# A change to a kernel

A Trainium2 kernel in raw Bass. Each change is traced through the code before it is run; then its result is given, and at the end why.

## The inputs

From the reference program:

~~~python
D_MODEL = 1024
BATCH = 1
SEQ = 1024
DEPTH = 2
DEC_BATCH = 8
DEC_SEQ = 8
PAST_LEN = 1024
PAGE_SIZE = 128
H_A = 4
DH_A = D_MODEL // 8
W_A = H_A * DH_A
CHUNK_A = 64
DH = 64
ROT_DIM = DH // 4
ROPE_THETA = 500000.0
BLK = 128
DIL_WINDOWS = (128, 512, 2048)
DIL_RATES = (1, 4, 16)
N_DIL = 3
H_B = D_MODEL // (2 * DH)
W_B = H_B * DH
H_C = D_MODEL // DH
KV_C = 2
WIN_C = 128
D_FF = 4 * D_MODEL
N_AB = (DEPTH + 1) // 2
N_C = DEPTH // 2
ALPHA = (2.0 * DEPTH) ** 0.25
BETA = (8.0 * DEPTH) ** -0.25
LN_EPS = 1e-5
IN_AB = 4 * W_A + 2 * H_A + 3 * N_DIL * W_B
OUT_AB = W_A + W_B
IN_C = (H_C + 2 * KV_C) * DH
OUT_C = H_C * DH
kernel_name = 'hybrid_mlstm_dilated_swa_decoder_step'
_drawn_inputs = setup_inputs
def setup_inputs(seed: int = 0) -> dict:
    key = jax.random.key(seed)
    ks = jax.random.split(key, 24)
    def nrm(k, shape, scale):
        return jax.random.normal(k, shape, jnp.float32) * scale
    b_gate = jnp.concatenate([nrm(ks[10], (N_AB, H_A), 0.1),
                              jnp.linspace(3.0, 6.0, H_A, dtype=jnp.float32)[None, :] + nrm(ks[11], (N_AB, H_A), 0.1)], axis=-1)
    return {
        'x_prompt': nrm(ks[0], (BATCH, SEQ, D_MODEL), 1.0),
        'x_sample': nrm(ks[1], (DEC_BATCH, DEC_SEQ, D_MODEL), 1.0),
        'state_mlstm_C': nrm(ks[2], (N_AB, DEC_BATCH, H_A, DH_A, DH_A), DH_A ** -0.5),
        'state_mlstm_n': nrm(ks[3], (N_AB, DEC_BATCH, H_A, DH_A), 0.5),
        'state_mlstm_m': nrm(ks[4], (N_AB, DEC_BATCH, H_A), 1.0),
        'cache_dil1_kv': nrm(ks[5], (N_AB, DEC_BATCH, min(DIL_WINDOWS[0], PAST_LEN), 2, H_B, DH), 1.0),
        'cache_dil2_kv': nrm(ks[6], (N_AB, DEC_BATCH, min(DIL_WINDOWS[1], PAST_LEN), 2, H_B, DH), 1.0),
        'cache_dil3_kv': nrm(ks[7], (N_AB, DEC_BATCH, min(DIL_WINDOWS[2], PAST_LEN), 2, H_B, DH), 1.0),
        'cache_swa_kv': nrm(ks[8], (N_C, DEC_BATCH, min(WIN_C, PAST_LEN), 2, KV_C, DH), 1.0),
        'w_in_ab': nrm(ks[9], (N_AB, D_MODEL, IN_AB), D_MODEL ** -0.5),
        'b_gate_ab': b_gate,
        'w_out_ab': nrm(ks[12], (N_AB, OUT_AB, D_MODEL), BETA * OUT_AB ** -0.5),
        'w_in_c': nrm(ks[13], (N_C, D_MODEL, IN_C), D_MODEL ** -0.5),
        'sinks_c': nrm(ks[14], (N_C, H_C), 0.5),
        'w_out_c': nrm(ks[15], (N_C, OUT_C, D_MODEL), BETA * OUT_C ** -0.5),
        'ln1_g': 1.0 + nrm(ks[16], (DEPTH, D_MODEL), 0.05),
        'ln1_b': nrm(ks[17], (DEPTH, D_MODEL), 0.02),
        'ln2_g': 1.0 + nrm(ks[18], (DEPTH, D_MODEL), 0.05),
        'ln2_b': nrm(ks[19], (DEPTH, D_MODEL), 0.02),
        'w_up': nrm(ks[20], (DEPTH, D_MODEL, D_FF), D_MODEL ** -0.5),
        'w_down': nrm(ks[21], (DEPTH, D_FF, D_MODEL), BETA * D_FF ** -0.5),
    }
def setup_inputs(seed=0):
    import zlib
    import numpy as np
    out = dict(_drawn_inputs(seed))
    spreads = {}
    factors = {'sinks_c': 8.0}
    for name, (base, spread) in spreads.items():
        noise = np.random.default_rng([zlib.crc32(name.encode()), seed]).standard_normal(out[name].shape)
        drawn = base * np.exp(spread * noise) if base else spread * noise
        out[name] = __import__('jax').numpy.asarray(drawn.astype(out[name].dtype))
    for name, factor in factors.items():
        out[name] = (out[name] * factor).astype(out[name].dtype)
    return out
~~~

## The kernel

This version passes the check below. Parts that the changes do not touch are left out, as marked.

~~~python
import math
from collections import namedtuple
from contextlib import ExitStack
import numpy as np
import concourse.bass as bass
from concourse import mybir
F32 = mybir.dt.float32
F32R = mybir.dt.float32r
ALU = mybir.AluOpType
ACT = mybir.ActivationFunctionType
AX = mybir.AxisListType
P = 128
D = 1024
KT = D // P
SEQ = 1024
NT = SEQ // P
BD, TD = 8, 8
NS = BD * TD
# ... lines 19 to 21 left out
HB, DH = 8, 64
WB = HB * DH
NG = 3
# ... lines 25 to 30 left out
ALPHA = 4.0 ** 0.25
# ... lines 32 to 34 left out
SROW = WB + 2 * HB
IN_AB = 4 * WA + 2 * HA + 3 * NG * WB
QB0 = 4 * WA + 2 * HA
def constants():
# ... lines 39 to 83 left out
    for late in ("m_samp", "halfsel"):
        c[late] = c.pop(late)
    at, cols = {}, 0
# ... lines 87 to 91 left out
CONST, CONST_AT, ROPE, TOKENS = constants()
RESIDENT = CONST_AT["m_samp"][0]
class Count:
    def __init__(self, sem, per=1, credit=0, pre=0):
        self.sem, self.per, self.credit, self.pre = sem, per, credit, pre
# ... lines 97 to 100 left out
class Phase:
    def __init__(self, nc, env):
        self.nc, self.env, self.stack, self.given = nc, env, ExitStack(), []
    def enter_context(self, manager):
        self.given.append(self.stack.enter_context(manager))
        return self.given[-1]
# ... lines 107 to 113 left out
    def release_spent(self):
        if self.env["spent"]:
            self.env["spent"].stack.close()
# ... lines 117 to 119 left out
        self.env["spent"] = self
        return False
# ... lines 122 to 128 stand in the diff
        return [t.rearrange("(n two p) c -> two n p c", two=2, p=P)[par, n_half]]
    if rate == 4:
# ... lines 131 to 158 left out
    def full(self, *key):
        b, before = self.at[key]
        return self.full_sem[b], before + 1
    def free(self, *key):
        b, before = self.at[key]
        return self.free_sem[b], before + 1
    def empty(self, *key):
        b, before = self.at[key]
        return self.free_sem[b], before
@own_semaphores
def attention(nc, env, name, groups, cfg):
# ... lines 170 to 176 left out
    UT = KX // P
    QT = QW // P
    PAIRS = H // 2
    TILES = NT + 1
    N = TILES * len(groups)
# ... lines 182 to 193 left out
    def rows_of(n):
        return P if n % TILES < NT else NS
# ... lines 196 to 232 left out
    with ExitStack() as ctx:
        def sb(nm, shape, dt=F32):
            taken[0] += 4 * math.prod(shape[1:])
            return ctx.enter_context(nc.sbuf_tensor(f"{name}_{nm}", shape, dt))
        def ps(nm):
            return ctx.enter_context(nc.psum_tensor(f"{name}_{nm}", [P, 512], F32))
        def sem(nm):
            return env["sems"].enter_context(nc.semaphore(f"{name}_{nm}"))
# ... lines 241 to 245 left out
        banks = Banks(sem, {"a": 4, "b": 2, "c": 2}, uses())
        x_loaded = [sem(f"x_loaded{i}") for i in range(2)]
# ... lines 248 to 251 left out
        x_hi, x_lo, w_hi, w_lo = sem("x_hi"), sem("x_lo"), sem("w_hi"), sem("w_lo")
        max_ready, exp_done, roped = (sem(nm) for nm in ("max_ready", "exp_done", "roped"))
        sk_ready, sink_done, dve_step, scaled = sem("sk_ready"), sem("sink_done"), sem("dve_step"), sem("scaled")
        follow = cfg["follow"](psum, banks) if cfg["follow"] else None
# ... lines 256 to 258 left out
        prob = sb("prob", [P, H, 2 * P])
        qk = [sb(f"qk{i}", [P, QW + KX]) for i in range(2)]
        v = [sb(f"v{i}", [P, KW]) for i in range(3)]
        kT = [sb(f"kT{i}", [P, UT, P]) for i in range(2)]
# ... lines 263 to 266 left out
        pT = sb("pT", [P, 2 * H, P])
        oT = [sb(f"oT{i}", [P, PAIRS, P]) for i in range(2 if swa else 1)]
        MX = 0 if swa else H * DH
# ... lines 270 to 275 left out
        nmx = sb("nmx", [P, H])
# ... lines 277 to 291 left out
        def bank(*key):
            return psum[banks.at[key][0]]
# ... lines 294 to 303 left out
        def raw_x(n, half):
            src = xn[n % 2] if tiled else bank(n, "x", half)
            src = src.rearrange("p (k t) -> p k t", t=P)
# ... lines 307 to 317 left out
        with nc.Block() as block:
            @block.sync
            def _(sp):
                def load_x(n):
# ... lines 322 to 325 left out
                    src = cfg["x"][i * P:(i + 1) * P, :] if i < NT else cfg["xs"]
# ... lines 327 to 340 left out
                def store_o(n):
# ... lines 342 to 347 left out
                    for src, dst in zip(halves(osb[index(n) % 2][:, 0:width], parts), parts):
                        sp.dma_start(dst, src).then_inc(o_stored[index(n) % 2], 16)
# ... lines 350 to 366 left out
                for n in range(-1, N):
# ... lines 368 to 370 left out
                        store_o(n - 1)
# ... lines 372 to 377 stand in the diff
                        if kv_parts(n + 1):
# ... lines 379 to 381 left out
                    if n + 2 < N:
# ... lines 383 to 389 left out
                    if follow and n == 2:
                        for c in range(2):
                            sp.wait_ge(*lo_count(0, c, 1))
                        for u in range(4):
                            follow["load_w"](sp, u)
                    if n + 1 < N:
                        g, i = (n + 1) // TILES, (n + 1) % TILES
                        if i < NT:
# ... lines 398 to 403 stand in the diff
                            for c in range(2):
                                sp.wait_ge(*lo_count(g, 1 + c, 1))
                                cfg["load_chunk"](sp, g + 1, c, staged(g + 1, c))
                        if i == 1 and g + 1 == len(groups) and cfg["prefetch"]:
# ... lines 408 to 415 left out
                for slot in range(2):
                    if kv_count(N, 2, slot):
                        sp.wait_ge(kv_stored[slot], kv_count(N, 2, slot))
                for slot in range(3):
                    if kv_count(N, 3, slot):
                        sp.wait_ge(kv_stored[2 + slot], kv_count(N, 3, slot))
# ... lines 422 to 621 left out
                def rest_of_weights(g, c):
                    for half, ks in enumerate(halves_of_k):
                        dve.wait_ge(w_hi, hi_count(g, c, half))
                        dve.tensor_tensor(w_part(1, c)[:, ks, :], staged(g, c)[:, ks, :], w_part(0, c)[:, ks, :].bitcast(F32),
                                          ALU.subtract).then_inc(w_lo, 1)
# ... lines 627 to 777 left out
        def sb(nm, shape, dt=F32):
            return ctx.enter_context(nc.sbuf_tensor(f"m_{nm}", shape, dt))
        def sem(nm):
            return env["sems"].enter_context(nc.semaphore(f"m_{nm}"))
# ... lines 782 to 790 left out
        kT = sb("kT", [P, HA, P])
# ... lines 792 to 794 left out
        rows = sb("rows", [P, P])
        ial = sb("ial", [HA, 1])
        ild = sb("ild", [HA, HA])
        cols = sb("cols", [P, P])
# ... lines 799 to 810 left out
        late = ExitStack()
# ... lines 812 to 834 left out
        x_loaded = [sem(f"x_loaded{i}") for i in range(2)]
# ... lines 836 to 838 left out
        w_hi, w_lo, x_hi, x_lo = sem("w_hi"), sem("w_lo"), Count(sem("x_hi"), 2), Count(sem("x_lo"), 2)
# ... lines 840 to 872 left out
        def raw_x(par, half, rows=P):
# ... lines 874 to 1247 left out
                def rest_of_weights(c):
                    for half, ks in enumerate(halves_of_k):
                        dve.wait_ge(w_hi, 2 * c + half + 1)
                        dve.tensor_tensor(w_low[c][:, ks, :], w_raw[c][:, ks, :], w_high[c][:, ks, :].bitcast(F32), ALU.subtract).then_inc(w_lo, 1)
# ... lines 1252 to 1423 left out
        last = dve.bn_stats(t["stats"][0:rows, half, :], y[:, half * 512:(half + 1) * 512])
# ... lines 1425 to 1445 left out
def window_sample_and_projection(nc, env, cfg, prior_psum, prior):
# ... lines 1447 to 1449 left out
    KEYS = P + TD
    HB4 = BD // 2
    NTT = NT + 1
    def rows_of(n):
        return P if n < NT else NS
# ... lines 1455 to 1474 left out
    with ExitStack() as ctx:
        def sb(nm, shape, dt=F32):
            return ctx.enter_context(nc.sbuf_tensor(f"wp_{nm}", shape, dt))
        def sem(nm):
            return env["sems"].enter_context(nc.semaphore(f"wp_{nm}"))
# ... lines 1480 to 1486 left out
        kT = sb("kT", [P, BD, P])
        knT = sb("knT", [P, NS])
        prob = sb("prob", [P, BD, KEYS])
        pn = sb("pn", [P, BD * (NS + TD)])
        mx, nmx, den, sk = (sb(x, [P, BD]) for x in ("mx", "nmx", "den", "sk"))
        sinkc = sb("sinkc", [P, 1])
        pT = sb("pT", [P, BD, P])
# ... lines 1494 to 1497 left out
        wo = [sb(f"wo_{x}", [P, KT, D], F32R) for x in ("hi", "lo")]
# ... lines 1499 to 1503 left out
        banks = Banks(sem, {"t": 2, "y": 2, "k": 2, "s": 2}, uses())
        def bank(*key):
            return psum[banks.at[key][0]]
        def blocks(bank, w=P):
# ... lines 1508 to 1516 left out
        kv_loaded, new_loaded, sink_loaded, gb_loaded, cleared, step = (
            sem(x) for x in ("kv_loaded", "new_loaded", "sink_loaded", "gb_loaded", "cleared", "step"))
        w_loaded = [sem(f"w_loaded{u}") for u in range(4)]
        x_loaded = [sem(f"x_loaded{i}") for i in range(2)]
        m_loaded = [sem(f"m_loaded{i}") for i in range(2)]
        ob_stored, m_hi, m_lo, w_hi, w_lo = (sem(x) for x in ("ob_stored", "m_hi", "m_lo", "w_hi", "w_lo"))
# ... lines 1523 to 1543 left out
        def rest_of_weights(dve, u):
            dve.wait_ge(w_hi, u + 1)
            dve.tensor_tensor(w_unit(wo[1], u), staged(u), w_unit(wo[0], u).bitcast(F32), ALU.subtract).then_inc(w_lo, 1)
# ... lines 1547 to 1563 left out
        def emit(block):
# ... lines 1565 to 1727 left out
            def _(dve):
# ... lines 1729 to 1735 left out
                def queries():
# ... lines 1737 to 1739 left out
                    for a in range(KVC):
                        for two in range(2):
                            src = heads[two * DH:(two + 1) * DH, :, a * G // 2:(a + 1) * G // 2, :]
# ... lines 1743 to 1777 left out
                def norm_tile(n):
# ... lines 1779 to 1782 left out
                    for c in range(2):
                        cs = slice(c * 512, (c + 1) * 512)
# ... lines 1785 to 1802 left out
                dve.wait_ge(gb_loaded, 32)
                for n in range(NTT):
# ... lines 1805 to 1811 left out
                    if n == 4:
# ... lines 1813 to 1824 stand in the diff
    NTT = NT + 1
    def rows_of(n):
        return P if n < NT else NS
# ... lines 1828 to 1845 left out
    with ExitStack() as ctx:
        def sb(nm, shape, dt=F32):
            return ctx.enter_context(nc.sbuf_tensor(f"sp_{nm}", shape, dt))
        def ps(nm):
# ... lines 1850 to 1856 stand in the diff
        after_split = cfg["w"].rearrange("p k n -> p (k n)")
# ... lines 1858 to 1890 stand in the diff
        stored = [sem(f"stored{i}") for i in range(2)]
        w_hi, w_lo, q_ready, max_ready, e_done, m_hi = (
            sem(nm) for nm in ("w_hi", "w_lo", "q_ready", "max_ready", "e_done", "m_hi"))
        delta_ready, exp_done, products, summed, merged = (sem(nm) for nm in ("delta_ready", "exp_done", "products", "summed", "merged"))
# ... lines 1895 to 1900 stand in the diff
                def cache_rows(n, which):
# ... lines 1902 to 1905 left out
                def load_keys(n):
                    for g in (1, 2, 0):
                        cols = slice(BLOCKS[g][0] * WB, (BLOCKS[g][-1] + 1) * WB)
                        sp.dma_start(keys[n % 2][:, cols], cfg["keysT"][n, :, cols]).then_inc(k_loaded[n % 2][g], 16)
                def load_values(n):
# ... lines 1911 to 1915 left out
                    for g in range(NG):
# ... lines 1917 to 1924 stand in the diff
                    else:
                        sp.dma_start(mixt[0:NS, :], cfg["mix"][SEQ:SEQ + NS, :]).then_inc(m_loaded, 16)
                def load_groups(n):
                    for g in range(NG):
                        sp.dma_start(og[:, g, :], cfg["og"][g][n * P:(n + 1) * P, :]).then_inc(og_loaded, 16)
# ... lines 1930 to 1935 left out
                def load_ahead(m):
                    sp.wait_ge(stored[m % 2], 16 * (m // 2 + 1))
                    cfg["load_acc"](sp, m)
# ... lines 1939 to 1951 stand in the diff
                env["sems"].clear_spent(sp)
                for n in range(NTT + 2):
                    if 1 <= n <= BD:
# ... lines 1955 to 1960 stand in the diff
                        sp.wait_ge(*banks.full(BD - 1, "o"))
                        for m in range(6):
                            load_ahead(m)
                            if m == 2:
                                cfg["prefetch"](sp)
# ... lines 1966 to 1980 stand in the diff
                        sp.wait_ge(*banks.full(n, "m", 1))
                        load_mix(n + 1)
# ... lines 1983 to 1990 stand in the diff
                    used, before = banks.empty(*key)
                    if before:
                        pe.wait_ge(used, before)
                    for dst, src in zip(outs, ins):
                        last = pe.transpose(dst, src, ident[0:src.shape[0], 0:src.shape[0]])
                    last.then_inc(banks.full(*key)[0], 1)
                def scores(n):
                    pe.wait_ge(q_ready, n + 1)
# ... lines 1999 to 2005 stand in the diff
                        first, w = BLOCKS[g][0], len(BLOCKS[g]) * P
                        for u in range(PAIRS):
                            last = pe.matmul(bank(n, "s", i)[u * PR:(u + 1) * PR, 0:w], qblk[:, g * PAIRS + u, :],
                                             kT[n % 2][:, first:first + w // P, u, :], start=True, stop=True)
                        if i < 2:
                            last.then_inc(banks.full(n, "s", i)[0], 1)
                    for g in range(NG):
                        for u in range(PAIRS):
                            last = pe.matmul(bank(n, "s", 2)[u * PR:(u + 1) * PR, P + g * TD:P + (g + 1) * TD], qblk[:, g * PAIRS + u, :],
                                             qkT[:, 1, g * PAIRS + u, n * TD:(n + 1) * TD], start=True, stop=True)
                    last.then_inc(banks.full(n, "s", 2)[0], 1)
                def project(n, c):
                    rows = rows_of(n)
# ... lines 2019 to 2025 stand in the diff
                        for k in range(KT):
                            hi, low = (w[:, k, c * 512:(c + 1) * 512] for w in wo)
# ... lines 2028 to 2044 left out
                def mix_transposes(n):
# ... lines 2046 to 2049 left out
                    for half in range(2):
                        cs = [(4 * half + j) * P for j in range(4)]
# ... lines 2052 to 2083 left out
            def prob_out(copy, eng, n, j):
                eng.wait_ge(*banks.full(n, "p", j))
                if j < 2:
                    copy(pT[:, 4 * j:4 * j + 4, :].rearrange("p c r -> p (c r)"), bank(n, "p", j)[:, :]).then_inc(banks.free(n, "p", j)[0], 1)
                    return
                copy(pT[:, 8, :], bank(n, "p", j)[:, 0:P])
                copy(pTn[:, :], bank(n, "p", j)[0:NG * TD, P:2 * P]).then_inc(banks.free(n, "p", j)[0], 1)
            @block.scalar
            def _(act):
                def mix_out(n):
                    rows = rows_of(n)
# ... lines 2095 to 2097 left out
                                       bank(n, "m", half)[:, :].rearrange("p (k t) -> p k t", t=P)[:, :, 0:rows]).then_inc(m_hi, 1)
                def group_weights(n):
# ... lines 2100 to 2118 stand in the diff
                        prob_out(nc.scalar.copy, act, n, 0)
                        prob_out(nc.scalar.copy, act, n, 2)
                    if n < NTT:
                        mix_out(n)
                    if n + 1 < NT:
                        group_weights(n + 1)
            @block.gpsimd
            def _(pool):
                pool.memset(qblk[:, :, :], 0.0).then_inc(zeroed, 1)
                for n in range(NT):
                    if n < NT:
                        pool.wait_ge(products, n + 1)
                        pool.tensor_tensor(part[0][:, :], part[0][:, :], part[1][:, :], ALU.add).then_inc(summed, 1)
                        pool.wait_ge(summed, n + 1)
                        pool.tensor_tensor(mixt[:, WA:D], mixt[:, WA:D], part[0][:, :], ALU.add).then_inc(merged, 1)
            @block.vector
            def _(dve):
# ... lines 2136 to 2166 left out
                def deltas(n):
                    dve.wait_ge(og_loaded, 48 * (n + 1))
                    peak = og[:, :, WB:WB + HB]
                    link(dve.tensor_tensor(top[:, :], peak[:, 0, :], peak[:, 1, :], ALU.max))
                    link(dve.tensor_tensor(top[:, :], top[:, :], peak[:, 2, :], ALU.max))
                    dve.tensor_tensor(dl[:, :, :], peak, top[:, :].rearrange("p (o h) -> p o h", o=1).broadcast_to([P, NG, HB]),
                                      ALU.subtract).then_inc(delta_ready, 1)
# ... lines 2174 to 2187 left out
                def mix_rest(n):
                    rows = rows_of(n)
                    for half in range(2):
                        dve.wait_ge(m_hi, 2 * n + half + 1)
                        ks = slice(4 * half, 4 * half + 4)
                        dst = mT[1][:, ks, :] if rows == P else mT[0][:, ks, NS:2 * NS]
                        dve.tensor_tensor(dst, bank(n, "m", half)[:, :].rearrange("p (k t) -> p k t", t=P)[:, :, 0:rows],
# ... lines 2195 to 2225 stand in the diff
                        for c in range(2):
                            dve.wait_ge(*banks.free(n - 2, "y", c))
                        statistics(dve, link, t, rows_of(n - 2), y[0:rows_of(n - 2), :], ln_ready)
                    if n < NT:
                        merge(n)
                    if n >= 2:
                        if n >= 4:
                            dve.wait_ge(stored[n % 2], 16 * ((n - 2) // 2))
                        if n == 2:
                            dve.wait_ge(gb_loaded, 32)
                        o = yn[n % 2][0:rows_of(n - 2), :]
                        centre_and_gain(dve, t, rows_of(n - 2), y[0:rows_of(n - 2), :], o, gb).then_inc(normed.sem, 1)
                        scale_and_shift(dve, link, t, rows_of(n - 2), rstd_ready, n - 2, o, bb).then_inc(out_ready.sem, 1)
                    if 1 <= n <= NTT:
# ... lines 2240 to 2245 stand in the diff
                        mix_rest(n)
                    if n + 1 < NT:
# ... lines 2248 to 2253 stand in the diff
LN_GROUPS = ((0, 1), (2, 3), (4,), (5, 6), (7,), (8,))
FH = FF // 2
CHUNK = FH // 2
UW = 1024
# ... lines 2258 to 2270 left out
QUADRANTS = ((2, 1), (1, 1), (2, 2), (1, 2))
W_SLOTS, R_SLOTS, B_SLOTS = 5, 4, 3
# ... lines 2273 to 2302 left out
        self.sem, self.at = sem, {}
# ... lines 2304 to 2307 left out
def mlp_tensors(nc, name, order):
# ... lines 2309 to 2318 left out
    with ExitStack() as early:
        for key in order:
            if key[0] in "WR":
                early.enter_context(nc.sbuf_tensor(f"{name}_{key}_front", [P, UW], F32))
                tiles[f"{key}_raw"] = early.enter_context(nc.sbuf_tensor(f"{name}_{key}_raw", [P, UW], F32))
                continue
            for nm in small if key == "small" else [key]:
                early.enter_context(nc.sbuf_tensor(f"{name}_{nm}_room", shapes[nm][0], F32))
    with ExitStack() as late:
        for key in order:
            if key[0] in "WR":
                for x in ("hi", "lo"):
                    tiles[f"{key}_{x}"] = late.enter_context(nc.sbuf_tensor(f"{name}_{key}_{x}", [P, UW], F32R))
                continue
            for nm in small if key == "small" else [key]:
                tiles[nm] = late.enter_context(nc.sbuf_tensor(f"{name}_{nm}", *shapes[nm]))
# ... lines 2335 to 2343 left out
def mlp(nc, env, name, cfg, tiles):
    cst = env["cst"]
    ident = cst("ident")
    NTT = NT + 1
    def sem(nm):
        return env["sems"].enter_context(nc.semaphore(f"{name}_{nm}"))
    def rows_of(n):
        return P if n < NT else NS
# ... lines 2352 to 2355 left out
    w_raw, w_hi, w_lo = ([tiles[f"W{i}_{x}"] for i in range(W_SLOTS)] for x in ("raw", "hi", "lo"))
# ... lines 2357 to 2362 left out
    late = h[:, QUADRANTS.index((1, 1)), :]
# ... lines 2364 to 2457 left out
        for dest, last in (((2, 1), 2), ((1, 2), 3), ((1, 1), 7), ((2, 2), 6)):
# ... lines 2459 to 2468 left out
    x_stored, xs_loaded = sem("x_stored"), sem("xs_loaded")
# ... lines 2470 to 2474 left out
    gb_loaded, step, cleared, folded = sem("gb_loaded"), sem("step"), sem("cleared"), sem("folded")
    meaned, varied, root_ready, out_ready = (Count(sem(x)) for x in ("meaned", "varied", "root_ready", "out_ready"))
    stored = cfg["stored"]
# ... lines 2478 to 2490 left out
        s, before = w_loaded[u % W_SLOTS]
# ... lines 2492 to 2515 left out
    def emit(block):
        @block.sync
        def _(sp):
            def load_second(key, src):
# ... lines 2520 to 2522 left out
                sp.dma_start(second[b % B_SLOTS][:, :], src).then_inc(b_loaded[b % B_SLOTS], 16)
            def stored_x(side, m):
# ... lines 2525 to 2530 stand in the diff
                if u < UNITS:
# ... lines 2532 to 2538 left out
                if s == 0:
                    for half in range(2):
                        sp.wait_ge(t_out, (2, 6)[half])
                        sp.wait_ge(t_out2, (2, 3)[half])
                        sp.dma_start(x_store[half], xT_raw[half].rearrange("p k t -> p (k t)")).then_inc(x_stored, 16)
                    sp.dma_start(xs_store, hs[:, 4:12, :].rearrange("p k t -> p (k t)")).then_inc(x_stored, 16)
                for e in LOADED.get(s, ()):
                    en = ENTRIES[e]
                    side, other, _ = product(en.q).moving
                    if e == 8:
                        sp.wait_ge(x_stored, 48)
# ... lines 2550 to 2554 left out
                if s == 36:
                    sp.wait_ge(sop_low, 3)
                    sp.wait_ge(x_stored, 48)
# ... lines 2558 to 2572 left out
        def _(pe):
# ... lines 2574 to 2595 left out
            def sample(u):
# ... lines 2597 to 2600 left out
                for k in range(4 if pr.up else 2):
                    if pr.up:
                        both, cols = sop[:, at + k, :], slice(k * 256, (k + 1) * 256)
# ... lines 2604 to 3098 left out
    return dict(emit=emit)
# ... lines 3100 to 3103 left out
def program(nc, a, o):
    with ExitStack() as ctx:
        def dram(nm, shape):
            return nc.dram_tensor(nm, shape, F32, kind="Internal").ap()
        def sem(nm):
            return ctx.enter_context(nc.semaphore(nm))
# ... lines 3110 to 3118 left out
        w_group = front.enter_context(nc.sbuf_tensor("w_group", [P, KT, 2 * WB], F32))
# ... lines 3120 to 3129 left out
        def cst(nm, DRAM=False):
            c0, w = CONST_AT[nm]
            return (a["const"] if DRAM else consts)[:, c0:c0 + w]
        og = [dram(f"og{g}", (SEQ, SROW)) for g in range(NG)]
        zs = dram("zs", (NS, 3 * NG * WB))
        mix = dram("mix", (SEQ + NS, D))
        xp = a["x_prompt"][0]
        xs = a["x_sample"].rearrange("b t d -> (b t) d")
# ... lines 3138 to 3141 left out
        def early_sem(nm):
            early_list.append(early_sems.enter_context(nc.semaphore(nm)))
            return early_list[-1]
        env = {"cst": cst, "const": a["const"], "sems": ctx, "const_loaded": const_loaded, "spent": None}
        w_sems = {}
        def load_chunk(eng, dst, c, name, ranges, src):
            if name not in w_sems:
                w_sems[name] = [sem(f"w_{name}{i}") for i in range(len(ranges))]
            c0, width = ranges[c]
            eng.dma_start(dst, src.rearrange("(k p) n -> p k n", p=P)[:, :, c0:c0 + width]).then_inc(w_sems[name][c], 16)
# ... lines 3152 to 3171 left out
        mlstm(nc, env, dict(
# ... lines 3173 to 3176 left out
            load_consts=lambda sp: sp.dma_start(consts[:, :], a["const"][:, 0:RESIDENT]).then_inc(const_loaded, 16),
            load_weights=load_m, load_first=load_m_first, prefetch=prefetch_first))
        def dilated(g):
# ... lines 3180 to 3189 left out
            def spread(sp, i, par):
                old = CACHE[g]
                kept = KEEP_S[g] - TD
                src = cache_in.rearrange("(b two) s x h d -> two b s (x h d)", two=2)[par, i, old - kept:old, :]
                dst = out_s.rearrange("(b two) s x h d -> two b s (x h d)", two=2)[par, i, 0:kept, :]
                sp.dma_start(dst, src).then_inc(copied, 16)
# ... lines 3196 to 3199 left out
            def copy_sample(sp):
                src = zs.rearrange("(b t) (j g c) -> j g b t c", t=TD, j=3, g=NG)
                dst = out_s.rearrange("b s x h d -> x b s (h d)")
                for j in (1, 2):
# ... lines 3204 to 3215 stand in the diff
        mixT_c = dram("mixT_c", (NT, P, D))
        mix_c = dram("mix_c", (NS, D))
        xT_f = dram("xT_f", (2, P, KT * 512))
        xsT_f = dram("xsT_f", (P, KT * NS))
        f_sems = [[sem(f"f{layer}_{nm}") for nm in ("stored_a", "stored_b")] for layer in range(2)]
        f_w_loaded = [sem(f"f_w_loaded{i}") for i in range(W_SLOTS)]
        GIVEN = 4
        def feed_forward(run, layer, tiles, **more):
            if layer == 0:
                def out(n):
                    return x_mid[1][n * P:n * P + (P if n < NT else NS), :]
            else:
                def out(n):
                    return o[0][0, n * P:(n + 1) * P, :] if n < NT else o[1].rearrange("b t d -> (b t) d")
            return run(nc, env, f"f{layer}", dict(weights_of(layer), out=out, acc=w_group, pairs=f_pairs, x_store=xT_f, xs_store=xsT_f,
                                          g=a["ln2_g"][layer:layer + 1, :], b=a["ln2_b"][layer:layer + 1, :], ends=layer == 1,
                                          stored=f_sems[layer], given=GIVEN, **more), tiles)
        def weights_of(layer):
            return dict(w_up=a["w_up"][layer], w_down=a["w_down"][layer], w_loaded=[(s, layer * len(range(i, UNITS, W_SLOTS))) for i, s in enumerate(f_w_loaded)])
        def prefetch_mlp(layer, tiles):
            def run(sp):
                for u in range(GIVEN):
                    load_w(sp, weights_of(layer), tiles, u)
            return run
        def windowed():
# ... lines 3241 to 3253 left out
            attention(nc, env, "c", [dict(
                rate=1, mask="m_swa", rope=a["rope"][0], out=mixT_c, kv_tiles="last",
                kv_rows=lambda i, par, which: [out_p[:, which, :]], spread=spread, store_sample=store_sample, copy_sample=copy_sample)],
# ... lines 3257 to 3263 stand in the diff
        c_slots = [w_group[:, 2:4, :].rearrange("p a n -> p (a n)").rearrange("p (k n) -> p k n", k=KT),
# ... lines 3265 to 3283 stand in the diff
            env["sems"].release_spent()
            return window_sample_and_projection(nc, env, dict(
                cache=a["cache_swa_kv"][0], zs=zs_c, sinks=a["sinks_c"][0:1, :], w=w_group[:, 2:8, :].rearrange("p a n -> p (a n)"),
                wo=a["w_out_c"][0], x=x_mid[1], mix=mix_c, mixT=mixT_c, acc=[w_group[:, n, :] for n in range(NT)], prefetch=prefetch_mlp(1, f1_tiles),
# ... lines 3288 to 3290 left out
        env["spent"].stack.enter_context(early_sems)
        windowed()
        front.close()
        with nc.Block() as block:
            @block.sync
            def _(sp):
                sp.wait_ge(copied, 16 * ((NG + 1) * BD + 2 * NG + 1))
# ... lines 3298 to 3335 left out
~~~

## The check

Each version is built for the chip and then run in the instruction-level simulator with its race detector on. The run must end, and the outputs must be finite and agree with the reference within bounds. A version can fail by a data race, a semaphore race, a deadlock, NaN or inf, wrong values, a read of memory that it has not written, or a refusal by the build. The simulator fills memory that was never written with NaN and refuses most reads of bytes that still belong to an earlier tile.

## Change 1, to the kernel above

~~~diff
--- before.py
+++ after.py
@@ -122,7 +122,7 @@
 def own_semaphores(phase):
     def run(nc, env, *more):
         with Phase(nc, env):
-            phase(nc, env, *more)
+            return phase(nc, env, *more)
     return run
 def row_tiles(t, rate, n_half, par):
     if rate == 1:
@@ -372,6 +372,9 @@
                     if (n + 1) % TILES == NT and n + 2 < N:
                         sp.wait_ge(*lo_count((n + 2) // TILES, 0, 1))
                         cfg["load_chunk"](sp, (n + 2) // TILES, 2, staged((n + 2) // TILES, 2))
+                    if n + 1 == N - 1 and cfg["near_end"]:
+                        sp.wait_ge(*banks.full(n + 1, "z", 0))
+                        cfg["near_end"](sp)
                     if n + 1 < N:
                         sp.wait_ge(roped, n + 1 + 1)
                         sp.wait_ge(*banks.free(n + 1, "z", V_CHUNK))
@@ -398,6 +401,8 @@
                             groups[g]["spread"](sp, i // 2, i % 2)
                         else:
                             sp.wait_ge(s_stored, 32 * (g + 1))
+                            if g + 1 == len(groups) and cfg["at_end"]:
+                                cfg["at_end"](sp)
                             groups[g]["copy_sample"](sp)
                         if i == 1 and g + 1 < len(groups):
                             load_rope(g + 1)
@@ -1813,12 +1818,14 @@
                         sample_out()
         return dict(mlp=ff, load_w=load_w, load_mix=load_mix, load_samples=load_samples, weights=weights, rest_of_weights=rest_of_weights,
                     mix_out=mix_out, mix_rest=mix_rest, emit=emit)
+LATE_AT, IO_AT = 8 * 1024, 131 * 1024
+KEY_BLOCKS = ((0,), (1, 2, 3, 4), (5, 6, 7, 8))
 @own_semaphores
 def sample_and_projection(nc, env, cfg):
     cst = env["cst"]
     ident = cst("ident")
     NB, PAIRS, PR = 9, HB // 2, 32
-    BLOCKS = ((0,), (1, 2, 3, 4), (5, 6, 7, 8))
+    BLOCKS = KEY_BLOCKS
     COL = {0: 8, 1: 0, 2: 1, 3: 2, 4: 3, 5: 4, 6: 5, 7: 6, 8: 7}
     NEW0 = NB * P
     KEYS = NEW0 + NG * TD
@@ -1850,7 +1857,7 @@
             return ctx.enter_context(nc.psum_tensor(f"sp_{nm}", [P, 512], F32))
         def sem(nm):
             return env["sems"].enter_context(nc.semaphore(f"sp_{nm}"))
-        late = sb("late", [P, CONST.shape[1] - RESIDENT])
+        late = cfg["late"]
         def late_cst(nm):
             c0, w = CONST_AT[nm]
             return late[:, c0 - RESIDENT:c0 - RESIDENT + w]
@@ -1858,33 +1865,40 @@
         values = after_split[:, 0:NB * WB].rearrange("p (b c) -> p b c", c=WB)
         vnew = after_split[0:NG * TD, NB * WB:NB * WB + WB]
         gb, bb = after_split[:, 6 * D:7 * D], after_split[:, 7 * D:8 * D]
-        qkT = sb("qkT", [P, 2, NG * PAIRS, NS])
+        prob = sb("prob", [P, KEYS])
+        xs = prob[0:NS, 0:D]
+        mx, nmx, den, rden, pick = (sb(nm, [P, w]) for nm, w in (("mx", 4), ("nmx", 1), ("den", 1), ("rden", 1), ("pick", 2)))
         qblk = sb("qblk", [P, NG * PAIRS, PR])
-        own_keys = sb("kT", [P, NB * WB])
-        keys = [own_keys[:, :], cfg["keys"].rearrange("p b c -> p (b c)")]
-        kT = [t.rearrange("p (b u k) -> p b u k", u=PAIRS, k=P) for t in keys]
-        prob = sb("prob", [P, KEYS])
-        mx, nmx, den, rden, pick = (sb(nm, [P, w]) for nm, w in (("mx", 4), ("nmx", 1), ("den", 1), ("rden", 1), ("pick", 2)))
-        pT = sb("pT", [P, NB, P])
-        pTn = sb("pTn", [NG * TD, P])
-        og = sb("og", [P, NG, SROW])
         top, dl, ed, tot, rt, cw = (sb(nm, shape) for nm, shape in (("top", [P, HB]), ("dl", [P, NG, HB]), ("ed", [P, NG, HB]),
                                                                      ("tot", [P, HB]), ("rt", [P, HB]), ("cw", [P, NG, HB])))
-        part = [sb(f"part{i}", [P, WB]) for i in range(2)]
         oh = sb("oh", [P, DH])
         ob = [sb(f"ob{i}", [P, DH]) for i in range(2)]
+        sb("gap_to_late", [P, 10])
+        sb("late_room", [P, CONST.shape[1] - RESIDENT])
+        qkT = sb("qkT", [P, 2, NG * PAIRS, NS])
+        pTn = sb("pTn", [NG * TD, P])
+        pT = sb("pT", [P, NB, P])
+        og = sb("og", [P, NG, SROW])
+        part = [sb(f"part{i}", [P, WB]) for i in range(2)]
         mixt = sb("mixt", [P, D])
         mT = [sb(f"mT_{x}", [P, KT, P], F32R) for x in ("hi", "lo")]
         wo = [sb(f"wo_{x}", [P, KT, D], F32R) for x in ("hi", "lo")]
+        other_keys = sb("other_keys", [P, NB * WB])
         t = ln_tiles(sb)
-        io = sb("io", [P, 4, D])
-        xt, y, yn = io[:, 0, :], io[:, 1, :], [io[:, 2, :], io[:, 3, :]]
-        fresh = io[0:NS, 0:3, :].rearrange("t a c -> t (a c)")
+        sb("gap_to_io", [P, 10])
+        sb("io_room", [P, 4, D])
+        sb("kT_room", [P, NB * WB])
+        keys = [cfg["keys"][:, :], other_keys[:, :]]
+        kT = [t_.rearrange("p (b u k) -> p b u k", u=PAIRS, k=P) for t_ in keys]
+        io = cfg["io"]
+        xt, y, yn = io[:, 1, :], io[:, 2, :], [io[:, 3, :], io[:, 0, :]]
+        fresh = io[0:NS, 1:4, :].rearrange("t a c -> t (a c)")
         psum = [ps(f"ps_{'sssyyttt'[b]}{b}") for b in range(8)]
         banks = Banks(sem, {"s": 3, "y": 2, "t": 3}, uses())
         def bank(*key):
             return psum[banks.at[key][0]]
-        fresh_loaded, late_loaded, gb_loaded, zeroed = sem("fresh_loaded"), sem("late_loaded"), sem("gb_loaded"), sem("zeroed")
+        fresh_loaded, late_loaded, gb_loaded, zeroed = cfg["fresh_loaded"], cfg["late_loaded"], sem("gb_loaded"), sem("zeroed")
+        xs_loaded = sem("xs_loaded")
         k_loaded = [[sem(f"k_loaded{par}{g}") for g in range(NG)] for par in range(2)]
         v_loaded, x_loaded, m_loaded, og_loaded = sem("v_loaded"), sem("x_loaded"), sem("m_loaded"), sem("og_loaded")
         ob_stored = [sem(f"ob_stored{i}") for i in range(2)]
@@ -1895,6 +1909,7 @@
         ln_ready, log_done, rstd_ready, normed, out_ready = (
             Count(sem(nm)) for nm in ("ln_ready", "log_done", "rstd_ready", "normed", "out_ready"))
         step = sem("step")
+        W_PARTS = (slice(0, 5), slice(5, KT))
         with nc.Block() as block:
             @block.sync
             def _(sp):
@@ -1917,8 +1932,7 @@
                         sp.dma_start(vnew[g * TD:(g + 1) * TD, :], cfg["zs"][n * TD:(n + 1) * TD, (2 * NG + g) * WB:(2 * NG + g + 1) * WB])\
                             .then_inc(v_loaded, 16)
                 def load_x(n):
-                    src = cfg["x"][n * P:(n + 1) * P, :] if n < NT else cfg["xs"]
-                    sp.dma_start(xt[0:rows_of(n), :], src).then_inc(x_loaded, 16)
+                    sp.dma_start(xt, cfg["x"][n * P:(n + 1) * P, :]).then_inc(x_loaded, 16)
                 def load_mix(n):
                     if n < NT:
                         sp.dma_start(mixt[:, 0:WA], cfg["mix"][n * P:(n + 1) * P, 0:WA]).then_inc(m_loaded, 16)
@@ -1939,13 +1953,10 @@
                 def store(n):
                     sp.wait_ge(out_ready.sem, out_ready.done(n))
                     sp.dma_start(cfg["out"][n * P:n * P + rows_of(n), :], yn[n % 2][0:rows_of(n), :]).then_inc(stored[n % 2], 16)
-                sp.dma_start(fresh, cfg["zs"][:, 0:2 * NG * WB]).then_inc(fresh_loaded, 16)
-                load_keys(0)
                 load_groups(0)
                 load_mix(0)
-                sp.dma_start(late[:, :], env["const"][:, RESIDENT:]).then_inc(late_loaded, 16)
                 load_keys(1)
-                sp.wait_ge(w_lo, 2)
+                sp.wait_ge(w_lo, 1)
                 load_values(0)
                 sp.wait_ge(*banks.full("q", 2))
                 load_x(0)
@@ -1955,6 +1966,7 @@
                         store_sample(n - 1)
                     if n == BD:
                         sp.wait_ge(*banks.full(NT - 1, "m", 1))
+                        sp.dma_start(xs, cfg["xs"]).then_inc(xs_loaded, 16)
                         for par in range(2):
                             sp.wait_ge(ob_stored[par], 16 * HB * (BD // 2))
                         load_mix(NT)
@@ -1966,15 +1978,19 @@
                     if n + 1 < NT:
                         sp.wait_ge(products, n + 1)
                         load_groups(n + 1)
+                    if n == NTT + 1:
+                        load_ahead(6)
+                        load_ahead(7)
                     if n >= 2:
                         store(n - 2)
-                    if 1 <= n < NTT:
+                    if 1 <= n < NT:
                         sp.wait_ge(*banks.free(n - 1, "y", 1))
                         load_x(n)
                     if n + 2 < BD:
                         sp.wait_ge(*banks.full(n, "s", 2))
                         load_keys(n + 2)
                     if n == 1:
+                        sp.wait_ge(w_lo, 2)
                         sp.dma_start(gb[:, :], cfg["g"].to_broadcast([P, D])).then_inc(gb_loaded, 16)
                         sp.dma_start(bb[:, :], cfg["b"].to_broadcast([P, D])).then_inc(gb_loaded, 16)
                     if n + 1 < NT:
@@ -1983,8 +1999,6 @@
                     if n + 1 < BD:
                         sp.wait_ge(*banks.full(n, "o"))
                         load_values(n + 1)
-                for m in range(6, NTT):
-                    load_ahead(m)
             @block.tensor
             def _(pe):
                 def transposes(outs, ins, *key):
@@ -1999,7 +2013,10 @@
                     if n == 0:
                         pe.wait_ge(*banks.free("q", 2))
                     for i, g in enumerate((1, 2, 0)):
-                        pe.wait_ge(k_loaded[n % 2][g], 16 * (n // 2 + 1))
+                        if n == 0:
+                            pe.wait_ge(cfg["first_keys"][g], 16)
+                        else:
+                            pe.wait_ge(k_loaded[n % 2][g], 16 * ((n + 1) // 2))
                         used, before = banks.empty(n, "s", i)
                         if before:
                             pe.wait_ge(used, before)
@@ -2019,7 +2036,7 @@
                     for half in range(2):
                         pe.wait_ge(*banks.free(n, "m", half))
                     for c in (c,):
-                        pe.wait_ge(w_lo, c + 1)
+                        pe.wait_ge(w_lo, 2)
                         used, before = banks.empty(n, "y", c)
                         if before:
                             pe.wait_ge(used, before)
@@ -2100,19 +2117,15 @@
                     act.wait_ge(delta_ready, n + 1)
                     nc.scalar.activation(dl[:, :, :], dl[:, :, :], ACT.Exp, scale=SCALE).then_inc(exp_done, 1)
                 act.wait_ge(cfg["w_sem"], 16)
-                for c in range(2):
-                    cs = slice(c * 512, (c + 1) * 512)
-                    nc.scalar.copy(wo[0][:, :, cs], cfg["w"][:, :, cs]).then_inc(w_hi, 1)
-                for i in range(3):
-                    act.wait_ge(*banks.full("q", i))
-                    nc.scalar.copy(qkT[:, :, :, :].rearrange("p a m t -> p (a m t)")[:, 512 * i:512 * (i + 1)], bank("q", i)[:, :])\
-                        .then_inc(banks.free("q", i)[0], 1)
-                group_weights(0)
+                for ks in W_PARTS:
+                    nc.scalar.copy(wo[0][:, ks, :], cfg["w"][:, ks, :]).then_inc(w_hi, 1)
                 for n in range(NTT + 2):
                     if n < BD:
                         act.wait_ge(max_ready, n + 1)
                         nc.scalar.activation(prob[:, :], prob[:, :], ACT.Exp, bias=nmx[:, :], scale=SCALE, accum_out=den[:, :])\
                             .then_inc(e_done, 1)
+                    if n == 0:
+                        group_weights(0)
                     if n >= 2:
                         root(nc, act, t, rows_of(n - 2), ln_ready, log_done, rstd_ready, n - 2)
                     if n < BD:
@@ -2195,31 +2208,39 @@
                                           mT[0][:, ks, 0:rows].bitcast(F32), ALU.subtract).then_inc(banks.free(n, "m", half)[0], 1)
                 def residual(n, c):
                     rows, cs = rows_of(n), slice(c * 512, (c + 1) * 512)
-                    dve.wait_ge(x_loaded, 16 * (n + 1))
+                    if n < NT:
+                        dve.wait_ge(x_loaded, 16 * (n + 1))
+                    else:
+                        dve.wait_ge(xs_loaded, 16)
                     if n:
                         dve.wait_ge(normed.sem, normed.done(n - 1))
                     dve.wait_ge(*banks.full(n, "y", c))
-                    last = dve.scalar_tensor_tensor(out=y[0:rows, cs], in0=xt[0:rows, cs], scalar=ALPHA, in1=bank(n, "y", c)[0:rows, :],
+                    x = xt if n < NT else xs
+                    last = dve.scalar_tensor_tensor(out=y[0:rows, cs], in0=x[0:rows, cs], scalar=ALPHA, in1=bank(n, "y", c)[0:rows, :],
                                                     op0=ALU.mult, op1=ALU.add)
                     if rows < P:
                         link(last)
                         last = dve.tensor_tensor(y[0:NS, cs], y[0:NS, cs], bank(n, "y", c)[NS:2 * NS, :], ALU.add)
                     last.then_inc(banks.free(n, "y", c)[0], 1)
-                def rest_of_weights(c):
-                    cs = slice(c * 512, (c + 1) * 512)
-                    dve.wait_ge(w_hi, c + 1)
-                    dve.tensor_tensor(wo[1][:, :, cs], cfg["w"][:, :, cs], wo[0][:, :, cs].bitcast(F32), ALU.subtract).then_inc(w_lo, 1)
-                rest_of_weights(0)
+                def rest_of_weights(i):
+                    ks = W_PARTS[i]
+                    dve.wait_ge(w_hi, i + 1)
+                    dve.tensor_tensor(wo[1][:, ks, :], cfg["w"][:, ks, :], wo[0][:, ks, :].bitcast(F32), ALU.subtract).then_inc(w_lo, 1)
+                for i in range(3):
+                    dve.wait_ge(*banks.full("q", i))
+                    dve.tensor_copy(qkT[:, :, :, :].rearrange("p a m t -> p (a m t)")[:, 512 * i:512 * (i + 1)], bank("q", i)[:, :])\
+                        .then_inc(banks.free("q", i)[0], 1)
                 dve.wait_ge(zeroed, 1)
                 for i in range(2):
                     dve.wait_ge(*banks.free("q", i))
                 queries(0)
-                rest_of_weights(1)
-                deltas(0)
+                rest_of_weights(0)
                 dve.wait_ge(late_loaded, 16)
                 for n in range(NTT + 2):
                     if n < BD:
                         maxima(n)
+                    if n == 0:
+                        deltas(0)
                     if n + 1 < BD:
                         queries(n + 1)
                     if n >= 2:
@@ -2240,6 +2261,8 @@
                         residual(n - 1, 0)
                     if n < BD:
                         prob_out(dve.tensor_copy, dve, n, 1)
+                    if n == 0:
+                        rest_of_weights(1)
                     if 1 <= n <= NTT:
                         residual(n - 1, 1)
                     if n < NTT:
@@ -2248,6 +2271,7 @@
                         deltas(n + 1)
                     if n < BD:
                         finish(n)
+        return stored[NT % 2], 16 * (NT // 2 + 1)
 NTOK = SEQ + NS
 FIRST_PARTS = 135 * 1024
 ORDER = (0, 1, 2, 3, NT, 4, 5, 6, 7)
@@ -2525,6 +2549,7 @@
                 l, half = side
                 return x_store[half - 1, :, (4 * (l - 1) + 2 * m) * 512:(4 * (l - 1) + 2 * m + 2) * 512]
             if cfg["x_loaded"]:
+                cfg["load_last"](sp)
                 env["sems"].clear_spent(sp)
             for s in range(-4, UNITS):
                 u = s + 4
@@ -3204,12 +3229,28 @@
                     sp.dma_start(dst[j - 1, :, KEEP_S[g] - TD:KEEP_S[g], :], src[j, g]).then_inc(copied, 16)
             return dict(rate=rate, mask="m_pair" if rate == 16 else "m_dil", rope=a["rope"][g], out=og[g], kv_tiles=("last", "odd", "all")[g],
                         kv_rows=kv_rows, spread=spread, store_sample=store_sample, copy_sample=copy_sample)
+        with ExitStack() as early:
+            early.enter_context(nc.sbuf_tensor("sp_first_room", [P, LATE_AT // 4], F32))
+            sp_late = early.enter_context(nc.sbuf_tensor("sp_late", [P, CONST.shape[1] - RESIDENT], F32))
+            early.enter_context(nc.sbuf_tensor("sp_second_room", [P, (IO_AT - LATE_AT) // 4 - CONST.shape[1] + RESIDENT], F32))
+            sp_io = early.enter_context(nc.sbuf_tensor("sp_io", [P, 4, D], F32))
+            sp_keys = early.enter_context(nc.sbuf_tensor("sp_kT", [P, 9 * WB], F32))
         wo_sem0 = early_sem("wo_loaded0")
+        first_keys = [early_sem(f"first_keys{g}") for g in range(NG)]
+        fresh_loaded, late_loaded = early_sem("fresh_loaded"), early_sem("late_loaded")
+        def load_first_keys(sp):
+            for g in (1, 2, 0):
+                cols = slice(KEY_BLOCKS[g][0] * WB, (KEY_BLOCKS[g][-1] + 1) * WB)
+                sp.dma_start(sp_keys[:, cols], a["keysT"][0, :, cols]).then_inc(first_keys[g], 16)
+            sp.dma_start(sp_late[:, :], a["const"][:, RESIDENT:]).then_inc(late_loaded, 16)
+        def load_fresh(sp):
+            sp.dma_start(sp_io[0:NS, 1:4, :].rearrange("t a c -> t (a c)"), zs[:, 0:2 * NG * WB]).then_inc(fresh_loaded, 16)
         def prefetch_wo0(sp):
             sp.dma_start(w_group[:, :, :], a["w_out_ab"][0].rearrange("(k p) n -> p k n", p=P)).then_inc(wo_sem0, 16)
         attention(nc, env, "g", [dilated(g) for g in range(NG)], dict(
             heads=HB, qw=WB, kw=WB, sinks=None, x_tiles=a["xT"], ahead=dict(x=g_x, w=g_w0), w=w_group, w_sems=[w_sems[f"g{g}"] for g in range(NG)], out_norm=False,
             chunks=[(WB, [("qk", 0, WB)]), (WB, [("qk", WB, WB)]), (WB, [("v", 0, WB)])], slots=[0, 512], x_given=(), prefetch=prefetch_wo0, follow=None,
+            near_end=load_first_keys, at_end=load_fresh,
             load_chunk=lambda sp, g, c, dst: load_chunk(sp, dst, c, f"g{g}", group_ranges(g), w_in)))
         x_mid = [dram(f"x_mid{i}", (SEQ + NS, D)) for i in range(2)]
         zs_c = dram("zs_c", (NS, (HC + 2 * KVC) * DH))
@@ -3257,7 +3298,7 @@
                 dict(heads=HC, qw=HC * DH, kw=KVC * DH, sinks=a["sinks_c"][0:1, :], x_tiles=None, x=x_mid[1][0:SEQ, :],
                      xs=x_mid[1][SEQ:SEQ + NS, :], w_sems=[w_sems["c"]], out_norm=True, x_given=[w_group[:, n, :] for n in range(2)],
                      chunks=[(2 * KVC * DH, [("qk", HC * DH, KVC * DH), ("v", 0, KVC * DH)]), (512, [("qk", 0, 512)]), (512, [("qk", 512, 512)])],
-                     slots=c_slots, prefetch=None, follow=projection, x_stored=[(f_sems[0][0], 16 * 5), (f_sems[0][1], 16 * 4)],
+                     slots=c_slots, prefetch=None, near_end=None, at_end=None, follow=projection, x_stored=[(f_sems[0][0], 16 * 5), (f_sems[0][1], 16 * 4)],
                      load_chunk=lambda sp, g, c, dst: load_chunk(sp, dst, c, "c", c_ranges, a["w_in_c"][0])))
         c_ranges = [(HC * DH, 2 * KVC * DH), (0, 512), (512, 512)]
         w_sems["c"] = [sem(f"w_c{c}") for c in range(len(c_ranges))]
@@ -3265,19 +3306,19 @@
                    w_group[:, 4:8, :].rearrange("p a n -> p (a n)").rearrange("p (k n) -> p k n", k=KT)]
         f0_tiles = mlp_tensors(nc, "f0", (*(f"W{i}" for i in range(5)), *(f"b{i}" for i in range(3)), *(f"R{i}" for i in range(4)),
                                           "h", "acc8", "hs", "hn", "sop", "small"))
-        key_stack = ExitStack()
-        keys = key_stack.enter_context(nc.sbuf_tensor("sample_keys", [P, 9, WB], F32))
         x_loaded = [early_sem(f"x_loaded{i}") for i in range(3)]
         def load_acc(sp, n):
             rows, dst = (P, w_group[:, n, :]) if n < NT else (NS, f0_tiles["acc8"][0:NS, :])
             sp.dma_start(dst, x_mid[0][n * P:n * P + rows, :]).then_inc(x_loaded[n // 4], 16)
-        sample_and_projection(nc, env, dict(
-            keys=keys, keysT=a["keysT"], prefetch=prefetch_mlp(0, f0_tiles),
+        last_stored = sample_and_projection(nc, env, dict(
+            io=sp_io, keys=sp_keys, late=sp_late, first_keys=first_keys, fresh_loaded=fresh_loaded, late_loaded=late_loaded, keysT=a["keysT"], prefetch=prefetch_mlp(0, f0_tiles),
             load_acc=load_acc,
             caches=[a[f"cache_dil{g + 1}_kv"][0] for g in range(NG)], zs=zs, mix=mix, og=og, w=w_group, w_sem=wo_sem0, x=xp, xs=xs,
             out=x_mid[0], g=a["ln1_g"][0:1, :], b=a["ln1_b"][0:1, :]))
-        key_stack.close()
-        feed_forward(mlp_program, 0, f0_tiles, x_loaded=x_loaded, prefetch=lambda sp: load_chunk(sp, c_slots[0], 0, "c", c_ranges, a["w_in_c"][0]))
+        def load_last(sp):
+            sp.wait_ge(*last_stored)
+            load_acc(sp, NT)
+        feed_forward(mlp_program, 0, f0_tiles, x_loaded=x_loaded, load_last=load_last, prefetch=lambda sp: load_chunk(sp, c_slots[0], 0, "c", c_ranges, a["w_in_c"][0]))
         f1_tiles = mlp_tensors(nc, "f1", ("W0", "W1", "W2", "W3", "acc8", "W4", "R2", "R3", "hn", "h", "sop", "hs", "small", "pad",
                                           "b0", "b1", "b2", "R0", "R1"))
         def projection(psum, banks):
~~~

### Trace

1. Hunks in order.
- `own_semaphores` now returns the phase's result.
- In `attention` the sync queue gains `near_end` (after `banks.full(n + 1, "z", 0)` of the last tile) and `at_end` (after `s_stored` of the last group).
- `LATE_AT`, `IO_AT` and `KEY_BLOCKS` become module names.
- `sample_and_projection`: `late`, `io` and `keys[0]` come from outside. SBUF order changes, with gap and room tensors. `xs` is a view of `prob`. `xt, y, yn` move to io slots 1, 2, 3, 0. `fresh` moves to slots 1 to 3.
- The fresh, late and first-keys semaphores come from outside, and `xs_loaded` is new.
- Sync: the loads of fresh, late and keys 0 go, `w_lo` waits are split, the `xs` load is added, `load_ahead(6)` and `load_ahead(7)` move into the loop, and the trailing `for m in range(6, NTT)` loop is removed.
- PE: key waits and the `w_lo` wait change. ScalarE: the split goes by k parts, and the qkT copies leave. VectorE: it takes the qkT copies, and `residual` picks `xs`.
- `mlp` calls `load_last`. `program` makes the early tensors and semaphores.

2. Return through the `with`: does returning inside `with Phase` skip the exit? Python runs `__exit__` anyway. `stored[NT % 2], 16 * (NT // 2 + 1)` is `stored[0], 80`. Even tiles 0, 2, 4, 6, 8 make five stores of 16, which is 80. `load_last` waits on it before `env["sems"].clear_spent(sp)` on the same queue, so the clear comes after the wait.

3. Key counts: keys[0] for n = 0 waits `first_keys[g]` at 16, filled once per g by `load_first_keys`. For n = 1, `k_loaded[1][g]` waits 16 * (2 // 2) = 16, after `load_keys(1)`. For n = 2, `k_loaded[0][g]` waits 16 * (3 // 2) = 16; `load_keys(2)` is that semaphore's first load now. For n = 7, 16 * 4 = 64 with loads 1, 3, 5, 7. For n = 6, 16 * 3 = 48 with loads 2, 4, 6. The counts agree.

4. Weight split: `W_PARTS` covers k 0 to 4 and 5 to 7. `load_values(0)` writes `after_split` columns 0 to NB*WB = 4608 and `vnew` to 5120, which is exactly k 0 to 4 (5 * 1024). It waits `w_lo` at 1, posted by the subtraction of part 0, which itself waited for ScalarE's part-0 copy through `w_hi`. Both readers of those bytes are finished. gb and bb occupy k 6 and 7, and their loads now wait `w_lo` at 2. `project` waits for 2 as well, since all k are needed for either column half. The order holds.

5. Could the VectorE order deadlock on this split? VectorE does qkT, queries(0), part 0, then maxima(0), and part 1 later in trip 0. Sync reaches its `w_lo` 2 wait at n = 1. `load_values(0)` needs only 1. ScalarE issues both copies at its start without waiting for VectorE. PE's projection is for a tile after the trip-0 work. No cycle shows in the printed lines; PE's full loop is left out.

6. `xs` in `prob`: KEYS = 9 * 128 + 24 = 1176, so columns 0 to 1023 exist. The load at n = 8 follows `banks.full(NT - 1, "m", 1)`. The exp of sample 7 precedes the prob transposes, and the PE order of those against `mix_transposes(7)` is left out. ScalarE's printed order puts prob_out before mix_out. The wait also follows PE work in order if the transposes come first, which the unseen lines decide. `residual(8, c)` waits `xs_loaded` at 16, one load. Shape [64, 1024] fits `prob[0:NS, 0:D]`.

7. `fresh` in io slots 1 to 3: 3 * 1024 = 3072 columns = 2 * 3 * 512, matching the source. `load_x(0)` writes slot 1 after `banks.full("q", 2)`, when PE has transposed fresh. y (slot 2) and yn[0] (slot 3) are written later by VectorE, behind further PE results. Placement of `sp_io`, `sp_keys` and `sp_late` under the attention buffers depends on sizes that are left out; nothing is concluded on it.

8. Moved `load_ahead`: which bytes do tiles 6 and 7 land in? `load_acc` has `dst = (P, w_group[:, n, :])` for n < NT. `cfg["w"]` is `w_group`, [P, 8, 1024], and `after_split = cfg["w"].rearrange("p k n -> p (k n)")`. So `w_group[:, 6, :]` is columns 6D to 7D, which is `gb`; `w_group[:, 7, :]` is `bb`. These two are the layer norm's gain and bias, and the line `gb, bb = after_split[:, 6 * D:7 * D], after_split[:, 7 * D:8 * D]` is unchanged.

9. When is `gb` last read? VectorE's loop is `for n in range(NTT + 2)`, n = 0 to 10. In trip n it runs `centre_and_gain(..., o, gb)` and `scale_and_shift(..., bb)` for tile n - 2. Trip 10 handles tile 8, reading `gb` and `bb` on partitions 0 to 63.

10. What did the earlier version wait for? It issued tiles 6 to 8 after the loop. The last loop trip contained `store(8)`, with `sp.wait_ge(out_ready.sem, out_ready.done(8))`, so VectorE's last read of `bb`, and with it `gb`, was finished first. That is also why only `range(6)` was loaded inside the loop.

11. What does the new version wait for? At n == NTT + 1 = 10, `load_ahead(6)` waits `stored[0]` at 16 * 4 = 64: stores 0, 2, 4, 6. `load_ahead(7)` waits `stored[1]` at 64: stores 1, 3, 5, 7. Store 7 was issued at n = 9 after `out_ready.done(7)`. So the DMAs know tile 7 is normalised and say nothing about tile 8. `store(n - 2)` = `store(8)`, the only wait on `out_ready.done(8)`, stands after them on the queue.

12. Does some other wait order tile 8's read? The sync queue's remaining waits before that point concern `banks.full(BD - 1, "o")`, the tile-7 y banks and earlier stores; the printed ones do not involve tile 8's normalisation. In the other direction, VectorE waits `stored[0]` at 16 * ((10 - 2) // 2) = 64 for yn[0], then on `rstd_ready`; none waits on `x_loaded[1]`, the semaphore these DMAs raise. The DMA writes of x_mid rows into gb and bb and the VectorE reads for tile 8 have no order either way. The Trainium skill, in its architecture overview, states that engines run in parallel and synchronise only through semaphores, so unsynchronised access to one memory is a hazard.

13. Remaining: `load_last` for tile 8 writes `acc8` after its own store, ordered by the 80 count. `attention` for "c" passes `near_end=None, at_end=None`, so both tests are false.

14. Weighing: step 11 is a missing order present on every schedule, between DMA writes of `w_group[:, 6:8, :]` and VectorE's reads of `gb` and `bb` for tile 8. It may also spoil the sample rows of the output, but the race detector should meet it first. The placement of prefetched tiles in step 7 is unresolved and would, if wrong, be a race too. The forecast is a data race.

Verdict before the run: it fails with a data race (chance of passing: 6 in 100).

### Result

The version read memory that it had not written, or went out of bounds.

~~~text
RuntimeError: Attempt to read data for sbuf tensor sp_late (id: 106) accessed memory that's potentially conflicting with
  - sp_qkT (line 1855, 
~~~

## Trying a fix

The message, cut after `sp_qkT`, says that a read of `sp_late` meets bytes of `sp_qkT`. `program` places `sp_late` at `LATE_AT`, 8192 bytes per partition from the base. Before `gap_to_late` the phase allocates `prob` 4704, five small tiles 36, `qblk` 1536, the group-weight tiles 384, and `oh` with `ob` 768: 7428 bytes. `sb("gap_to_late", [P, 10])` adds only 40, so `late_room` starts at 7468 and `qkT` about 724 bytes before `sp_late` ends. VectorE's `qkT` copies overwrite that tail. The gap must supply 764 bytes, 191 floats; moving `LATE_AT` would disturb the placement under attention's buffers. The short `gap_to_io` is likely harmless, since only rooms follow it. The gain and bias race of steps 8 to 12 also stands; `store(8)` must precede the two loads.

~~~diff
--- before.py
+++ after.py
@@ -1874,5 +1874,5 @@
         oh = sb("oh", [P, DH])
         ob = [sb(f"ob{i}", [P, DH]) for i in range(2)]
-        sb("gap_to_late", [P, 10])
+        sb("gap_to_late", [P, 191])
         sb("late_room", [P, CONST.shape[1] - RESIDENT])
         qkT = sb("qkT", [P, 2, NG * PAIRS, NS])
@@ -1979,9 +1979,9 @@
                         sp.wait_ge(products, n + 1)
                         load_groups(n + 1)
+                    if n >= 2:
+                        store(n - 2)
                     if n == NTT + 1:
                         load_ahead(6)
                         load_ahead(7)
-                    if n >= 2:
-                        store(n - 2)
                     if 1 <= n < NT:
                         sp.wait_ge(*banks.free(n - 1, "y", 1))
~~~

With 191 floats the room reaches `sp_late`, and any allocator padding only moves `qkT` further past it. The loads of tiles 6 and 7 now follow the wait on `out_ready.done(8)`, so `gb` and `bb` are finished. The new risk is space: everything after `late_room` moves up, and `ln_tiles` must still end below `IO_AT`. Its size and the constants' width are left out. Placement under attention's buffers is a second unknown, so success is likely but not certain. Chance of passing: 72 in 100.

The patched version passed the check.

The patched version passed the check; it was not run on a chip. The patch cures the overlap. "The gap must supply 764 bytes, 191 floats" holds only if sizes are not rounded. Rounded up to 32 bytes each, the shortfall is 576 and 160 floats suffice; the run does not tell which holds. Both sums take the phase's first tensor to start where `sp_first_room` starts, and lines that bear on this are left out. No run tested the `store(8)` hunk alone; by the code it orders the two loads behind the last reads of `gb` and `bb`, giving up their overlap with them.

## Why change 1 failed

The rule is that for most reads, this one included, the bytes a read covers must still belong to the tensor it reads, and that rooms and gaps protect a tensor placed earlier only if they keep the writes of every other tensor off the bytes that it has still to read. It comes from the code and the message. Before the change, `late` was the phase's own `sb` tensor, so it was disjoint from `qkT`. By the code, a chip would read query data as constants.

The trace in hindsight. Step 7 fell short: "Placement of `sp_io`, `sp_keys` and `sp_late` under the attention buffers depends on sizes that are left out; nothing is concluded on it." It looked only at the attention phase. No step added up the new phase, although every size ahead of `late_room` is printed. The wait on `late_loaded` stands just before trip 0, so the refused read most likely comes in trip 0, long before the loads of trip 10. Step 14's ranking, and with it the forecast of a data race, was false. So was its sentence that a wrong placement "would, if wrong, be a race too": the run refused a read instead.

Step 12 names "the tile-7 y banks" wrongly: with `if 1 <= n < NT` the last such wait of the sync queue is for tile 6. Its conclusion does not rest on that, and steps 8 to 11 hold on the printed lines: `load_ahead(6)` and `load_ahead(7)` write over `gb` and `bb` before anything waits for `out_ready.done(8)`. The run stopped with another message, so it did not show that race. The patched version does not have it: both loads stand behind `store(8)` in the last trip.

To carry over. When a tensor is placed early at a fixed offset and a later phase only reserves room for it, add up the later phase's tensors in order, padding included, and check that no other live tensor reaches into its bytes before tracing semaphores.
